# Start-up parameter loads: splitting the pre-norm weight from the SSD convolution parameters and moving the latter to the late parameter batch

A Trainium2 kernel in raw Bass, reviewed for correctness before it was run.

## The reference

~~~python
import math
import jax, jax.numpy as jnp
from jax import lax
import numpy as np
D_MODEL = 1024
BATCH = 1
SEQ = 512
DEPTH = 1
CHUNK = 64
EPS = 1e-6
ATTN_HEADS = 16
ATTN_KV_HEADS = 4
HEAD_DIM = 64
WINDOW = 128
WINDOW_CHUNKS = WINDOW // CHUNK
ROPE_THETA = 10000.0
Q_W = ATTN_HEADS * HEAD_DIM
KV_W = ATTN_KV_HEADS * HEAD_DIM
SSD_INNER = 2 * D_MODEL
SSD_HEAD_DIM = 64
SSD_HEADS = SSD_INNER // SSD_HEAD_DIM
SSD_GROUPS = 4
SSD_HPG = SSD_HEADS // SSD_GROUPS
SSD_STATE = 128
SSD_CONV = 4
BC_W = SSD_GROUPS * SSD_STATE
SSD_CONV_DIM = SSD_INNER + 2 * BC_W
D_FF = 2816
FFN_CONV = 3
IN_WIDTHS = (Q_W, KV_W, KV_W, SSD_INNER, SSD_CONV_DIM, SSD_HEADS, D_MODEL, D_MODEL)
D_IN = sum(IN_WIDTHS)
kernel_name = "hybrid_swa_sink_ssd_convffn_block"
def _split(a, widths):
    outs, start = [], 0
    for w in widths:
        outs.append(a[..., start:start + w])
        start += w
    return outs
def rmsnorm(x, w):
    xf = x.astype(jnp.float32)
    y = xf * lax.rsqrt(jnp.mean(xf * xf, axis=-1, keepdims=True) + EPS)
    return (y * w.astype(jnp.float32)).astype(x.dtype)
def causal_dwconv(x, w, b):
    k_w = w.shape[0]
    s = x.shape[1]
    xp = jnp.pad(x, ((0, 0), (k_w - 1, 0), (0, 0)))
    out = b
    for k in range(k_w):
        out = out + xp[:, k:k + s] * w[k]
    return out
def rope(x, positions):
    half = HEAD_DIM // 2
    inv = 1.0 / (ROPE_THETA ** (jnp.arange(half, dtype=jnp.float32) * (2.0 / HEAD_DIM)))
    ang = positions.astype(jnp.float32)[..., None] * inv
    cos = jnp.cos(ang)[:, :, None, :]
    sin = jnp.sin(ang)[:, :, None, :]
    xf = x.astype(jnp.float32)
    x1, x2 = xf[..., :half], xf[..., half:]
    return jnp.concatenate([x1 * cos - x2 * sin, x2 * cos + x1 * sin], axis=-1).astype(x.dtype)
def banded_sink_attention(q, k, v, sinks):
    b, s = q.shape[:2]
    n_c = s // CHUNK
    rep = ATTN_HEADS // ATTN_KV_HEADS
    qc = q.reshape(b, n_c, CHUNK, ATTN_KV_HEADS, rep, HEAD_DIM)
    kc = k.reshape(b, n_c, CHUNK, ATTN_KV_HEADS, HEAD_DIM)
    vc = v.reshape(b, n_c, CHUNK, ATTN_KV_HEADS, HEAD_DIM)
    shifts = list(range(WINDOW_CHUNKS - 1, -1, -1))
    def band(t):
        return jnp.concatenate(
            [jnp.pad(t, ((0, 0), (sh, 0), (0, 0), (0, 0), (0, 0)))[:, :n_c] for sh in shifts], axis=2)
    kb, vb = band(kc), band(vc)
    key_shift = jnp.repeat(jnp.arange(WINDOW_CHUNKS - 1, -1, -1), CHUNK)
    valid = jnp.arange(n_c)[:, None] >= key_shift[None, :]
    scores = jnp.einsum('bcqgrd,bckgd->bcgrqk', qc, kb,
                        preferred_element_type=jnp.float32) * (1.0 / math.sqrt(HEAD_DIM))
    scores = jnp.where(valid[None, :, None, None, None, :], scores, -jnp.inf)
    sink = jnp.broadcast_to(sinks.astype(jnp.float32).reshape(1, 1, ATTN_KV_HEADS, rep, 1, 1),
                            scores.shape[:-1] + (1,))
    probs = jax.nn.softmax(jnp.concatenate([scores, sink], axis=-1), axis=-1)[..., :-1]
    out = jnp.einsum('bcgrqk,bckgd->bcqgrd', probs.astype(v.dtype), vb)
    return out.reshape(b, s, ATTN_HEADS * HEAD_DIM)
def ssd_mixer(z, xbc, dt_raw, conv_w, conv_b, dt_bias, a_log, d_skip, norm_w):
    b, s = z.shape[:2]
    n_c = s // CHUNK
    f32 = jnp.float32
    xbc = jax.nn.silu(causal_dwconv(xbc, conv_w, conv_b))
    xs, bm, cm = _split(xbc, (SSD_INNER, BC_W, BC_W))
    x = xs.astype(f32).reshape(b, n_c, CHUNK, SSD_GROUPS, SSD_HPG, SSD_HEAD_DIM)
    bm = bm.astype(f32).reshape(b, n_c, CHUNK, SSD_GROUPS, SSD_STATE)
    cm = cm.astype(f32).reshape(b, n_c, CHUNK, SSD_GROUPS, SSD_STATE)
    dt = jax.nn.softplus(dt_raw.astype(f32) + dt_bias.astype(f32))
    dt = dt.reshape(b, n_c, CHUNK, SSD_GROUPS, SSD_HPG)
    a = -jnp.exp(a_log.astype(f32)).reshape(SSD_GROUPS, SSD_HPG)
    a_dt = jnp.transpose(dt * a, (0, 3, 4, 1, 2))
    a_cs = jnp.cumsum(a_dt, axis=-1)
    xdt = x * dt[..., None]
    tri = jnp.tril(jnp.ones((CHUNK, CHUNK), dtype=bool))
    seg = a_cs[..., :, None] - a_cs[..., None, :]
    lmat = jnp.exp(jnp.where(tri, seg, -jnp.inf))
    cb = jnp.einsum('bclgn,bcsgn->bgcls', cm, bm)
    y_diag = jnp.einsum('bgjcls,bcsgjp->bclgjp', cb[:, :, None] * lmat, xdt)
    decay_states = jnp.transpose(jnp.exp(a_cs[..., -1:] - a_cs), (0, 3, 4, 1, 2))
    states = jnp.einsum('bcsgn,bcsgjp->bcgjpn', bm, xdt * decay_states[..., None])
    chunk_decay = jnp.exp(a_cs[..., -1])
    def step(carry, inp):
        st, dec = inp
        return carry * dec[..., None, None] + st, carry
    init = jnp.zeros((b, SSD_GROUPS, SSD_HPG, SSD_HEAD_DIM, SSD_STATE), f32)
    _, prev = lax.scan(step, init, (jnp.moveaxis(states, 1, 0), jnp.moveaxis(chunk_decay, 3, 0)))
    y_off = jnp.einsum('bclgn,cbgjpn->bclgjp', cm, prev)
    y_off = y_off * jnp.transpose(jnp.exp(a_cs), (0, 3, 4, 1, 2))[..., None]
    y = y_diag + y_off + x * d_skip.astype(f32).reshape(SSD_GROUPS, SSD_HPG)[:, :, None]
    y = y.reshape(b, s, SSD_INNER) * jax.nn.silu(z.astype(f32))
    yg = y.reshape(b, s, SSD_GROUPS, SSD_INNER // SSD_GROUPS)
    yg = yg * lax.rsqrt(jnp.mean(yg * yg, axis=-1, keepdims=True) + EPS)
    return (yg.reshape(b, s, SSD_INNER) * norm_w.astype(f32)).astype(z.dtype)
def setup_inputs(seed: int = 0) -> dict:
    key = jax.random.key(seed)
    ks = jax.random.split(key, 24)
    nrm = lambda k, shape, scale: jax.random.normal(k, shape, jnp.float32) * scale
    gain = lambda k, n: 1.0 + nrm(k, (DEPTH, n), 0.05)
    dt0 = jnp.exp(jax.random.uniform(ks[6], (DEPTH, SSD_HEADS), jnp.float32,
                                     math.log(1e-3), math.log(1e-1)))
    offsets = jax.random.randint(ks[1], (BATCH, 1), 0, 4096, dtype=jnp.int32)
    return {
        "x": nrm(ks[0], (BATCH, SEQ, D_MODEL), 1.0),
        "positions": offsets + jnp.arange(SEQ, dtype=jnp.int32)[None, :],
        "mix_pre_norm": gain(ks[2], D_MODEL),
        "w_in": nrm(ks[3], (DEPTH, D_MODEL, D_IN), D_MODEL ** -0.5),
        "attn_sinks": nrm(ks[4], (DEPTH, ATTN_HEADS), 0.5),
        "ssd_conv_w": nrm(ks[5], (DEPTH, SSD_CONV, SSD_CONV_DIM), SSD_CONV ** -0.5),
        "ssd_conv_b": nrm(ks[7], (DEPTH, SSD_CONV_DIM), 0.02),
        "ssd_dt_bias": dt0 + jnp.log(-jnp.expm1(-dt0)),
        "ssd_a_log": jnp.log(jax.random.uniform(ks[8], (DEPTH, SSD_HEADS), jnp.float32, 1.0, 16.0)),
        "ssd_d": 1.0 + nrm(ks[9], (DEPTH, SSD_HEADS), 0.05),
        "ssd_norm": gain(ks[10], SSD_INNER),
        "w_attn_out": nrm(ks[11], (DEPTH, Q_W, D_MODEL), Q_W ** -0.5),
        "w_ssd_out": nrm(ks[12], (DEPTH, SSD_INNER, D_MODEL), SSD_INNER ** -0.5),
        "w_out": nrm(ks[13], (DEPTH, D_MODEL, D_MODEL), D_MODEL ** -0.5),
        "mix_post_norm": gain(ks[14], D_MODEL),
        "ffn_pre_norm": gain(ks[15], D_MODEL),
        "w_up": nrm(ks[16], (DEPTH, D_MODEL, 2 * D_FF), D_MODEL ** -0.5),
        "ffn_conv_w": nrm(ks[17], (DEPTH, FFN_CONV, 2 * D_FF), FFN_CONV ** -0.5),
        "ffn_conv_b": nrm(ks[18], (DEPTH, 2 * D_FF), 0.02),
        "w_down": nrm(ks[19], (DEPTH, D_FF, D_MODEL), D_FF ** -0.5),
        "ffn_post_norm": gain(ks[20], D_MODEL),
    }
def reference(x, positions, mix_pre_norm, w_in, attn_sinks, ssd_conv_w, ssd_conv_b, ssd_dt_bias,
              ssd_a_log, ssd_d, ssd_norm, w_attn_out, w_ssd_out, w_out, mix_post_norm,
              ffn_pre_norm, w_up, ffn_conv_w, ffn_conv_b, w_down, ffn_post_norm):
    b, s, _ = x.shape
    h = x
    for l in range(DEPTH):
        u = rmsnorm(h, mix_pre_norm[l])
        proj = u @ w_in[l]
        q, k, v, z, xbc, dt_raw, g_a, g_b = _split(proj, IN_WIDTHS)
        q = rope(q.reshape(b, s, ATTN_HEADS, HEAD_DIM), positions)
        k = rope(k.reshape(b, s, ATTN_KV_HEADS, HEAD_DIM), positions)
        v = v.reshape(b, s, ATTN_KV_HEADS, HEAD_DIM)
        y_attn = banded_sink_attention(q, k, v, attn_sinks[l]) @ w_attn_out[l]
        y_ssd = ssd_mixer(z, xbc, dt_raw, ssd_conv_w[l], ssd_conv_b[l], ssd_dt_bias[l],
                          ssd_a_log[l], ssd_d[l], ssd_norm[l]) @ w_ssd_out[l]
        merged = jax.nn.sigmoid(g_a) * y_attn + jax.nn.sigmoid(g_b) * y_ssd
        h = h + rmsnorm(merged @ w_out[l], mix_post_norm[l])
        f = rmsnorm(h, ffn_pre_norm[l]) @ w_up[l]
        f = causal_dwconv(f, ffn_conv_w[l], ffn_conv_b[l])
        f_gate, f_val = _split(f, (D_FF, D_FF))
        f = (jax.nn.silu(f_gate) * f_val) @ w_down[l]
        h = h + rmsnorm(f, ffn_post_norm[l])
    return h
_drawn_inputs = setup_inputs
def setup_inputs(seed=0):
    import zlib
    import numpy as np
    out = dict(_drawn_inputs(seed))
    spreads = {}
    factors = {'attn_sinks': 8.0, 'ffn_conv_b': 3.464}
    for name, (base, spread) in spreads.items():
        noise = np.random.default_rng([zlib.crc32(name.encode()), seed]).standard_normal(out[name].shape)
        drawn = base * np.exp(spread * noise) if base else spread * noise
        out[name] = __import__('jax').numpy.asarray(drawn.astype(out[name].dtype))
    for name, factor in factors.items():
        out[name] = (out[name] * factor).astype(out[name].dtype)
    return out
~~~

## The kernel before

This version passed the check below.

Parts that the change does not touch are left out, as marked.

~~~python
from contextlib import ExitStack
import concourse.bass as bass
from concourse import mybir
F32 = mybir.dt.float32
F32R = mybir.dt.float32r
I32 = mybir.dt.int32
ALU = mybir.AluOpType
ACT = mybir.ActivationFunctionType
AX_X = mybir.AxisListType.X
P = 128
EPS = 1e-6
ROPE_THETA = 10000.0
MASKED = -1e30
MAGIC = 1.5 * 2.0 ** 23
TWO_PI = (6.28125, 1.9350051879882812e-03, 3.0199159819567529e-07)
PI = 3.1415925
def hybrid_block(nc, x, positions, mix_pre_norm, w_in, attn_sinks, ssd_conv_w, ssd_conv_b, ssd_dt_bias,
                 ssd_a_log, ssd_d, ssd_norm, w_attn_out, w_ssd_out, w_out, mix_post_norm,
                 ffn_pre_norm, w_up, ffn_conv_w, ffn_conv_b, w_down, ffn_post_norm, out):
    S, D = x.shape[1], x.shape[2]
    NT, KD = S // P, D // P
    NG = 4
    HD, QH = 64, 4
    SH = 8
    QW, KW = QH * HD, HD
    XW = SH * HD
    BLK = 2048
    QKV = QW + 2 * KW + SH
    HALF = HD // 2
    INNER, STATE_W = NG * XW, NG * P
    C_K = NG * QW
    C_V = C_K + NG * KW
    C_Z = C_V + NG * KW
    C_X = C_Z + INNER
    C_B = C_X + INNER
    C_C = C_B + STATE_W
    C_DT = C_C + STATE_W
    C_GA = C_DT + NG * SH
    C_GB = C_GA + D
    FF = w_down.shape[1]
    KF = FF // P
    XT = (INNER + 2 * STATE_W) // P
    KI = INNER // P
    TAPS = ssd_conv_w.shape[1]
    FTAPS = ffn_conv_w.shape[1]
    PER_G = 7
    NR1 = KI + KD + 2 * KF + FTAPS * 2 * KF - P
    N_C1 = PER_G * NG
    N_C2 = N_C1 + 2 * NG
    N_D = N_C2 + 3 * NG
    N_E = N_D + KD // 2
    N_F = N_E + KF
    w_in, w_at, w_so = w_in[0], w_attn_out[0], w_ssd_out[0]
    w_o, w_u, w_d = w_out[0], w_up[0], w_down[0]
    x2, out2 = x[0], out[0]
    ctx = ExitStack()
    with ctx:
        def sb(name, shape, dt=F32, where=ctx):
            return where.enter_context(nc.sbuf_tensor(name, shape, dt))
        def sem(name):
            return ctx.enter_context(nc.semaphore(name))
# ... lines 62 to 65 left out
        ulo = sb("ulo", [P, KD, S], F32R)
        oT = sb("oT", [P, KD, S])
        yT = sb("yT", [P, KI, S])
        ident = sb("ident", [P, P])
        par = sb("par", [P, 2, P])
        small = sb("small", [P, 64])
        fcw = sb("fcw", [P, FTAPS + 1, 2 * KF])
        fpar = sb("fpar", [P, 2, FTAPS + 1, 2])
        xin = yT[:, 0:8, :].rearrange("p a b -> p (a b)").rearrange("p (t d) -> p t d", t=NT)
        junk = yT[:, 8:16, :].rearrange("p a b -> p (a b)")
        gctx = ExitStack()
        prow = sb("prow", [P, 3, P], where=gctx)
        posi = sb("posi", [NT, P], I32, where=gctx)
        hp = sb("hp", [P, 3, NG * SH], where=gctx)
        sinks = sb("sinks", [P, NG * QH], where=gctx)
        hpg = sb("hpg", [P, 3, SH], where=gctx)
        sinkg = sb("sinkg", [P, QH], where=gctx)
        cwg = sb("cwg", [P, TAPS + 1, 6], where=gctx)
        inv = sb("inv", [P, HALF], where=gctx)
        cosT = sb("cosT", [P, NT, HALF], where=gctx)
        sinT = sb("sinT", [P, NT, 2, HALF], where=gctx)
        tri = sb("tri", [P, P], where=gctx)
        above_f = sb("above_f", [P, P], where=gctx)
        ones = sb("ones", [P, P], where=gctx)
        above = sb("above", [P, P], F32R, where=gctx)
# ... lines 91 to 133 left out
        ps = ctx.enter_context(nc.psum_tensor("ps", [P, 8, 512], F32))
        S_ = {}
# ... lines 136 to 162 left out
        TOK_BANK = (0, 1, 1, 7, 6)
        def loaded_by(i, q, per=PER_G):
            return 64 * (i * per + q // 2 + 1)
        @block.sync
        def _(sp):
            def put(n, pieces):
                if n >= 2:
                    sp.wait_ge(s["lo_done"], n - 1)
                for dst, src in pieces:
                    sp.dma_start(dst, src).then_inc(loaded[n % 2], 64 // len(pieces))
            def rows_of(w, k0, nk, c0, width):
                return w[k0 * P:(k0 + nk) * P, c0:c0 + width].rearrange("(k p) n -> p k n", p=P)
            for t in range(2):
                sp.dma_start(xin[:, t, :], x2[t * P:(t + 1) * P, :]).then_inc(x_in[t], 16)
            for k in range(TAPS):
                sp.dma_start(prow[k * XT:(k + 1) * XT, 0, :], ssd_conv_w[0, k].rearrange("(t c) -> t c", c=P)).then_inc(s["par_in"], 16)
            at = TAPS * XT
            for v in (ssd_conv_b[0], mix_pre_norm[0]):
                n = v.shape[0] // P
                sp.dma_start(prow[at:at + n, 0, :], v.rearrange("(t c) -> t c", c=P)).then_inc(s["par_in"], 16)
                at += n
            sp.dma_start(posi[:, :], positions[0].rearrange("(t c) -> t c", c=P)).then_inc(s["par_in"], 16)
            for t in range(2, NT):
                sp.dma_start(xin[:, t, :], x2[t * P:(t + 1) * P, :]).then_inc(x_in[t], 16)
            def late_parameters():
                rows = ffn_conv_w[0].rearrange("k (t c) -> (k t) c", c=P)
                sp.dma_start(prow[:, 2, :], rows[0:P]).then_inc(s["par2_in"], 16)
                at = 0
                for v in (ssd_norm[0], ffn_pre_norm[0], ffn_conv_b[0]):
                    n = v.shape[0] // P
                    sp.dma_start(prow[at:at + n, 1, :], v.rearrange("(t c) -> t c", c=P)).then_inc(s["par2_in"], 16)
                    at += n
                sp.dma_start(prow[at:at + FTAPS * 2 * KF - P, 1, :], rows[P:]).then_inc(s["par2_in"], 16)
            for g in range(NG):
                n = PER_G * g
                for h in range(2):
                    v = raw[(n + h) % 2][:, 0:4 * QKV].rearrange("p (k n) -> p k n", k=4)
                    put(n + h, [(v[:, :, 0:QW], rows_of(w_in, 4 * h, 4, g * QW, QW)),
# ... lines 201 to 205 left out
                if g == 0:
                    for j, v in enumerate((ssd_dt_bias, ssd_a_log, ssd_d)):
                        sp.dma_start(hp[:, j, :], v[0].partition_broadcast(P)).then_inc(s["consts_in"], 16)
                    sp.dma_start(sinks[:, :], attn_sinks[0].partition_broadcast(P)).then_inc(s["consts_in"], 16)
                v = raw[(n + 2) % 2].rearrange("p (k n) -> p k n", k=KD)
                put(n + 2, [(v[:, :, 0:P], rows_of(w_in, 0, KD, C_B + g * P, P)),
# ... lines 212 to 228 left out
            for b in range(KD // 2):
                put(N_D + b, [(raw[b % 2].rearrange("p (k n) -> p k n", k=2), rows_of(w_o, 2 * b, 2, 0, D))])
                if b == 0:
                    sp.wait_ge(s["split_lo"], KD + KI)
                    sp.dma_start(resid, x2.rearrange("(t p) d -> p t d", p=P)).then_inc(s["res_in"], 16)
                if b == KD // 2 - 1:
                    sp.wait_ge(s["mg_lo"], KD - 2)
                    sp.dma_start(normw[:, 0, :], mix_post_norm[0].partition_broadcast(P)).then_inc(s["res_in"], 16)
                    sp.dma_start(normw[:, 1, :], ffn_post_norm[0].partition_broadcast(P)).then_inc(s["res_in"], 16)
            for j in range(KF):
                put(N_E + j, [(wide(j % 2)[:, :, h * P:(h + 1) * P], rows_of(w_u, 0, KD, FF * h + P * j, P)) for h in range(2)])
            for b in range(KF // 2):
                put(N_F + b, [(raw[b % 2].rearrange("p (k n) -> p k n", k=2), rows_of(w_d, 2 * b, 2, 0, D))])
            for t in range(NT - 1):
                sp.wait_ge(s["e_ok"], t + 1)
                sp.dma_start(out2[t * P:(t + 1) * P, :], two(work[:, 2 * t:2 * t + 2, :])).then_inc(s["stored"], 16)
            for h in range(2):
                sp.wait_ge(s["e_ok"], NT + h)
                sp.dma_start(out2[S - P:S, 512 * h:512 * h + 512], work[:, 2 * NT - 2 + h, :]).then_inc(s["stored"], 16)
            sp.wait_ge(s["stored"], 16 * (NT + 1))
        @block.gpsimd
        def _(pool):
# ... lines 251 to 266 left out
            pool.affine_select(out=above_f[:, :], in_=above_f[:, :], compare_op=ALU.is_gt, fill=0.0, base=0,
                               pattern=[[-1, P]], channel_multiplier=1).then_inc(s["pool_c"], 1)
            def inverse_root(dst, ssum, scale, done):
                pool.tensor_scalar(dst, ssum, scale, EPS, ALU.mult, ALU.add).then_inc(s["pool_c"], 1)
                count[0] += 1
                pool.wait_ge(s["pool_c"], count[0])
                pool.tensor_tensor(dst, dst, small[:, 0:1], ALU.pow).then_inc(s[done], 1)
            count = [HALF + 3]
            def root_x(t):
# ... lines 276 to 280 left out
            NA = NT * HALF
            r3 = lambda a: a.rearrange("p (t k) -> p t k", t=NT)
            pool.wait_ge(s["posT_ok"], 1)
            link(pool.tensor_tensor(r3(w0[:, 0:NA]), small[:, 12:16].unsqueeze(2).to_broadcast([P, NT, HALF]),
                                    inv[:, :].unsqueeze(1).to_broadcast([P, NT, HALF]), ALU.mult))
# ... lines 286 to 301 left out
            def group(i, p):
                G = i * 2 + p
# ... lines 304 to 314 left out
                for t in range(NT):
                    T = G * NT + t
# ... lines 317 to 324 left out
                    pool.wait_ge(s["xdt_ok"], T + 1)
                    pool.tensor_tensor(view(xdtd), view(xdt), bc(dec[:, 0, t, :]), ALU.mult).then_inc(s["xdtd_ok"], 1)
                    pool.wait_ge(s["w_ok"], T)
                    pool.tensor_tensor(view(xd), x_tok[:, t, :].rearrange("p (h d) -> p h d", h=SH), bc(hpg[:, 2, :]),
# ... lines 329 to 334 left out
                    pool.wait_ge(s["yn_ok"], T)
                    pool.tensor_tensor(small[:, 17:18], small[:, 20:21], small[:, 0:1], ALU.pow).then_inc(s["yrstd"], 1)
            with pool.Fori(0, NG // 2) as i:
                group(i, 0)
# ... lines 339 to 357 left out
            link(pool.tensor_scalar(small[:, c:c + 1], small[:, 40 + NT:41 + NT], 1.0 / D, small[:, c:c + 1], ALU.mult, ALU.add))
            pool.tensor_tensor(small[:, c:c + 1], small[:, c:c + 1], small[:, 0:1], ALU.pow).then_inc(s["e_rstd"], 1)
        @block.scalar
        def _(act):
            def hi(sl, landed, n_next, width=BLK, into=None):
                act.wait_ge(loaded[sl], landed)
                if n_next is not None:
                    act.wait_ge(s["blk_done"], n_next)
                act.activation(whi[sl][:, 0:width] if into is None else into, raw[sl][:, 0:width], ACT.Copy).then_inc(s["hi_done"], 1)
            def square_x(t):
                act.wait_ge(x_in[t], 16)
                act.activation(junk[:, t * D:(t + 1) * D], xin[:, t, :], ACT.Square,
                               accum_out=small[:, 4 + t:5 + t]).then_inc(s["xsq"], 1)
            def u_hi(t):
                act.wait_ge(s["par_ok"], 2)
                act.wait_ge(s["u_plain"], t + 1)
                act.activation(uhi[:, :, t * P:(t + 1) * P], plain(t), ACT.Copy).then_inc(s["uhi_ok"], 1)
            square_x(0)
            square_x(1)
            act.wait_ge(s["parT_mm"], 2)
            NCP = (TAPS + 1) * XT
            act.activation(par[:, 0, NCP:P], ps[:, 7, NCP:P], ACT.Copy).then_inc(s["par_ok"], 1)
            act.activation(par[:, 0, 0:NCP], ps[:, 7, 0:NCP], ACT.Copy, scale=0.5).then_inc(s["par_ok"], 1)
            act.activation(small[:, 12:16], ps[:, 7, P:P + NT], ACT.Copy).then_inc(s["posT_ok"], 1)
            square_x(2)
            square_x(3)
            u_hi(0)
            hi(0, 64, None, 4 * QKV)
            u_hi(1)
            act.wait_ge(s["parT_mm"], 4)
            act.activation(par[:, 1, 0:KI], ps[:, 3, 0:KI], ACT.Copy, scale=0.5).then_inc(s["par_ok"], 1)
            act.activation(par[:, 1, KI:NR1], ps[:, 3, KI:NR1], ACT.Copy).then_inc(s["par_ok"], 1)
            act.activation(fcw[:, :, :].rearrange("p k t -> p (k t)")[:, 0:P], ps[:, 3, NR1:NR1 + P], ACT.Copy).then_inc(s["par_ok"], 1)
            u_hi(2)
            hi(1, 64, None, 4 * QKV)
            u_hi(3)
            act.wait_ge(s["ang_ok"], 1)
            act.activation(sinT[:, :, 1, :], tanh_c[:, 0, 0:NT * HALF].rearrange("p (t k) -> p t k", t=NT), ACT.Sin).then_inc(s["rope_tab"], 1)
            act.activation(cosT[:, :, :], tanh_c[:, 0, NT * HALF:2 * NT * HALF].rearrange("p (t k) -> p t k", t=NT), ACT.Sin).then_inc(s["rope_tab"], 1)
            act.wait_ge(s["consts_in"], 64)
            act.activation(hp[:, 1, :], hp[:, 1, :], ACT.Exp).then_inc(s["hp_ok"], 1)
            def group(i, p):
                G = i * 2 + p
# ... lines 401 to 403 left out
                def tap(f):
                    tile_done(act, G, f)
                    act.activation(conv[:, f, :], bank(4 + f % 4), ACT.Identity, scale=cwg[:, TAPS - 1, f:f + 1],
                                   bias=cwg[:, TAPS, f:f + 1]).then_inc(s["tapped"], 1)
                def tanh(f):
                    act.wait_ge(s["conv_ok"], G * 6 + (f + 1))
                    act.activation(tanh_c[:, f % 2, :], conv[:, f, :], ACT.Tanh).then_inc(s["tanhed"], 1)
                def turn_y(t, first_tile, b):
                    act.activation(yT[:, bass.ds(first_tile, 4), t * P:(t + 1) * P],
                                   bank(b).rearrange("p (f c) -> p f c", f=4), ACT.Copy).then_inc(s["yT_sb"], 1)
                def tok(f):
                    act.wait_ge(s["tok_mm"], G * 5 + (f + 1))
                    if f == 0:
                        act.activation(b_tok[:, :], bank(0), ACT.Copy).then_inc(s["tok_sb"], 1)
                    else:
                        act.activation(x_tok[:, :, (f - 1) * P:f * P], bank(TOK_BANK[f]).rearrange("p (t c) -> p t c", t=NT),
                                       ACT.Copy).then_inc(s["tok_sb"], 1)
                def build(t):
                    for h in range(SH):
                        act.activation(seg_hi[:, h // 4, (h % 4) * P:(h % 4 + 1) * P], tri[:, :], ACT.Copy,
                                       scale=adt_hi[:, t * SH + h:t * SH + h + 1].bitcast(F32)).then_inc(s["seg_hi_ok"], 1)
                act.wait_ge(s["u2_ok"], NT)
                act.wait_ge(s["yT_mm"], G * NT + 1)
                turn_y(NT - 1, i * 8 if p else i * (-8) + 12, 7)
                hi_next(1)
                for t in range(NT):
# ... lines 430 to 435 left out
                    vc = slice(QW + KW, QW + 2 * KW)
                    act.activation(va[0:64, t, :], ps[0:64, t, vc], ACT.Copy).then_inc(s["va_ok"], 1)
                    act.activation(va[64:128, t + 1, :], ps[64:128, t, vc], ACT.Copy).then_inc(s["va_ok"], 1)
                    act.activation(qkv_sb[:, t, :], bank(t, QKV), ACT.Copy).then_inc(s["qkv_sb"], 1)
                hi_next(2)
                act.wait_ge(s["params_ok"], G * 5 + 5)
                act.wait_ge(s["y_mm"], G * NT)
                tap(0)
                act.wait_ge(s["dtabs"], G + 1)
                act.activation(dtw[:, 2, :], dtw[:, 1, :], ACT.Exp, scale=-1.0).then_inc(s["dtexp"], 1)
                tap(1)
                tanh(0)
# ... lines 448 to 459 left out
                for j in range(3):
                    act.wait_ge(s["qkT_mm"], G * 3 + (j + 1))
                    act.activation(qT[:, j, :] if j < 2 else kT[:, :], bank(j), ACT.Copy,
                                   scale=HD ** -0.5 if j < 2 else 1.0).then_inc(s["qkT_sb"], 1)
                act.wait_ge(s["decay_mm"], G + 1)
                act.activation(dec[:, :, :, :].rearrange("p a t h -> p (a t h)"), bank(3, 3 * NT * SH), ACT.Exp).then_inc(s["decay_ok"], 1)
# ... lines 466 to 468 left out
                for t in range(NT):
                    T = G * NT + t
# ... lines 471 to 499 left out
                    act.wait_ge(s["wsq"], T)
                    act.activation(tanh_z[:, :], bank(t % 2), ACT.Tanh, scale=0.5).then_inc(s["ztanh"], 1)
                    if t:
                        act.wait_ge(s["yT_mm"], G * NT + (t + 1))
                        turn_y(t - 1, G * 4, 3)
                    act.wait_ge(s["pT_mm"], T + 1)
                    act.activation(pT[:, :, :].rearrange("p h l -> p (h l)"), bank(4), ACT.Copy).then_inc(s["pT_sb"], 1)
                    act.wait_ge(s["o_mm"], T + 1)
                    act.activation(oT[:, bass.ds(G * 2, 2), t * P:(t + 1) * P],
                                   bank(4, 2 * P).rearrange("p (f c) -> p f c", f=2), ACT.Copy, scale=0.5).then_inc(s["o_sb"], 1)
                    act.wait_ge(s["w_ok"], T + 1)
                    act.activation(tanh_z[:, :], yv[:, :], ACT.Square, accum_out=small[:, 16:17]).then_inc(s["wsq"], 1)
                hi_next(7, BLK if p else 4 * QKV)
            with act.Fori(0, NG // 2) as i:
# ... lines 514 to 516 left out
            for k in range(KD):
                act.activation(rhi[:, KD + k, :], oT[:, k, :], ACT.Copy).then_inc(s["split_hi"], 1)
            act.wait_ge(s["yT_mm"], NG * NT + 1)
            act.activation(yT[:, KI - 4:KI, (NT - 1) * P:S], bank(7).rearrange("p (f c) -> p f c", f=4), ACT.Copy).then_inc(s["yT_sb"], 1)
            SN = 0
            for k in range(KD):
                act.activation(rhi[:, k, :], yT[:, k, :], ACT.Copy, scale=par[:, 1, SN + k:SN + k + 1]).then_inc(s["split_hi"], 1)
            def gate_a(i, first=False):
# ... lines 525 to 527 left out
                for m in range(2):
# ... lines 529 to 532 left out
                    act.wait_ge(s["at_ok"], i * 2)
                    act.activation(tga[m], bank(m), ACT.Tanh, scale=0.5).then_inc(s["ga_tanh"], 1)
                hi(0, 64 * (i + (N_C1 // 2 + 2)), n + 1)
            gate_a(0, True)
# ... lines 537 to 540 left out
            for k in range(KD, KI):
                act.activation(rhi[:, k, :], yT[:, k, :], ACT.Copy, scale=par[:, 1, SN + k:SN + k + 1]).then_inc(s["split_hi"], 1)
            with act.Fori(0, NG // 2) as i:
                for q in range(6):
# ... lines 545 to 547 left out
                    if j == 0:
                        for m in range(2):
# ... lines 550 to 553 left out
                            act.wait_ge(s["so_ok"], i * 4 + 2 * r)
                            act.activation(tga[m], bank(4 + m), ACT.Tanh, scale=0.5).then_inc(s["gb_tanh"], 1)
            act.wait_ge(s["blk_done"], N_D - 2)
            for k in range(KD):
                act.wait_ge(s["so_ok"], k + 1)
                act.activation(uhi[:, k, :], oT[:, k, :], ACT.Copy).then_inc(s["mg_hi"], 1)
            def hi_of(n):
                hi(n % 2, 64 * (n // 2 + 1), n - 1)
            def h_hi(t):
                act.wait_ge(s["h_plain"], t + 1)
                act.activation(uhi[:, :, t * P:(t + 1) * P], plain(t), ACT.Copy).then_inc(s["h_hi"], 1)
            def out_square(t):
                if t < NT - 1:
# ... lines 567 to 571 left out
                act.activation(squares[0], two(ps[:, 2 * t:2 * t + 2, :]), ACT.Square,
                               accum_out=small[:, 24 + t:25 + t]).then_inc(s["d_sq"], 1)
            def h_square(t):
                act.wait_ge(s["d_h"], t + 1)
                if t:
                    act.wait_ge(s["h_sq"], t)
                act.activation(squares[1], resid[:, t, :], ACT.Square,
                               accum_out=small[:, 32 + t:33 + t]).then_inc(s["h_sq"], 1)
            def h_norm(t):
                act.wait_ge(s["h_rstd"], t + 1)
                act.activation(two(work[:, 2 * t:2 * t + 2, :]), resid[:, t, :], ACT.Copy,
                               scale=small[:, 36 + t:37 + t]).then_inc(s["hn_ok"], 1)
            for b in range(1, KD // 2):
                hi_of(N_D + b)
# ... lines 586 to 605 left out
            def up(i, first=False):
                for q in range(2):
                    n = i * 2 + (N_E + q)
                    J = i * 2 + q
# ... lines 610 to 622 left out
                    act.wait_ge(s["f_ok"], J + 1)
                    act.activation(rhi[:, bass.ds(J, 1), :], work[:, 3:4, :], ACT.Copy).then_inc(s["fhi_ok"], 1)
            up(0, True)
            with act.Fori(1, KF // 2) as i:
# ... lines 627 to 629 left out
            for t in range(NT - 1):
# ... lines 631 to 633 left out
                act.activation(squares[0], two(ps[:, 2 * t:2 * t + 2, :]), ACT.Square,
                               accum_out=small[:, 40 + t:41 + t]).then_inc(s["e_sq"], 1)
            for h in range(2):
                if h == 0:
# ... lines 638 to 640 left out
                act.activation(squares[1][:, 512 * h:512 * h + 512], bank(2 * NT - 2 + h), ACT.Square,
                               accum_out=small[:, 39 + NT + h:40 + NT + h]).then_inc(s["e_sq"], 1)
        @block.vector
        def _(dve):
# ... lines 645 to 647 left out
                ins.then_inc(s["dve_chain"], 1)
                dve.wait_ge(s["dve_chain"], links["base"] + links["n"])
            def lo(sl, done, width=BLK, h=None, into=None):
                dve.wait_ge(s["hi_done"], done)
                h = whi[sl][:, 0:width] if h is None else h
                dve.tensor_tensor(wlo[sl][:, 0:width] if into is None else into, raw[sl][:, 0:width], h.bitcast(F32),
                                  ALU.subtract).then_inc(s["lo_done"], 1)
            def heads(a, n, w):
                return a.unsqueeze(2).to_broadcast([P, n, w])
            dve.wait_ge(s["pool_c"], HALF + 3)
            link(dve.tensor_copy(above[:, :], above_f[:, :]))
            link(dve.memset(yv[:, :], 0.0))
            dve.wait_ge(s["par_in"], 16 * 7)
            link(dve.tensor_copy(rtmp[0:NT, 0:P], posi[:, :]))
            def weigh(t, turned, weight, done):
                dve.wait_ge(s[turned], t + 1)
                dve.tensor_tensor(plain(t), two(ps[:, 2 * t:2 * t + 2, :]).rearrange("p (k c) -> p k c", k=KD),
                                  weight.unsqueeze(2).to_broadcast([P, KD, P]), ALU.mult).then_inc(s[done], 1)
            def rest(t, hi_name, done, n=KD):
                dve.wait_ge(s[hi_name], t + 1)
                c = slice(t * P, (t + 1) * P)
                dve.tensor_tensor(ulo[:, 0:n, c], plain(t)[:, 0:n, :], uhi[:, 0:n, c].bitcast(F32), ALU.subtract).then_inc(s[done], 1)
            def scale_x(t):
                dve.wait_ge(s["rstd"], t + 1)
                dve.tensor_scalar(xin[:, t, :], xin[:, t, :], small[:, 8 + t:9 + t], None, ALU.mult).then_inc(s["xn"], 1)
            def weigh_x(t):
                dve.wait_ge(s["par_ok"], 1)
                weigh(t, "xT_mm", par[:, 0, (TAPS + 1) * XT:(TAPS + 1) * XT + KD], "u_plain")
            def rest_x(t):
                rest(t, "uhi_ok", "u_ok", KD // 2)
            scale_x(0)
            scale_x(1)
            weigh_x(0)
            scale_x(2)
            scale_x(3)
            weigh_x(1)
            rest_x(0)
            lo(0, 1, 4 * QKV)
            weigh_x(2)
            rest_x(1)
# ... lines 688 to 690 left out
            lo(1, 2, 4 * QKV)
            dve.wait_ge(s["par_ok"], 5)
            fl = fcw[:, :, :].rearrange("p k t -> p (k t)")
            nb = KI + KD
# ... lines 695 to 702 left out
            def group(i, p):
                G = i * 2 + p
# ... lines 705 to 710 left out
                        sh = TAPS - 1 - k
                        ins = dve.scalar_tensor_tensor(out=conv[:, f, sh:], in0=ps[:, 4 + f % 4, 0:S - sh],
                                                       scalar=cwg[:, k, f:f + 1], in1=conv[:, f, sh:], op0=ALU.mult, op1=ALU.add)
                        if k:
                            link(ins)
                        else:
                            ins.then_inc(s["conv_ok"], 1)
                def silu(f):
                    dve.wait_ge(s["tanhed"], G * 6 + (f + 1))
                    dve.scalar_tensor_tensor(out=conv[:, f, :], in0=tanh_c[:, f % 2, :], scalar=1.0, in1=conv[:, f, :],
                                             op0=ALU.add, op1=ALU.mult).then_inc(s["silu_ok"], 1)
                dve.wait_ge(s["xd_ok"], G * NT)
                cw = par[:, 0, 0:(TAPS + 1) * XT].rearrange("p (k t) -> p k t", k=TAPS + 1)
                dve.tensor_copy(cwg[:, :, 2:6], cw[:, :, bass.ds(G * 4, 4)]).then_inc(s["params_ok"], 1)
                dve.tensor_copy(cwg[:, :, 0:1], cw[:, :, bass.ds(G + INNER // P, 1)]).then_inc(s["params_ok"], 1)
                dve.tensor_copy(cwg[:, :, 1:2], cw[:, :, bass.ds(G + (INNER + STATE_W) // P, 1)]).then_inc(s["params_ok"], 1)
                dve.tensor_copy(hpg[:, :, :], hp[:, :, bass.ds(G * SH, SH)]).then_inc(s["params_ok"], 1)
                dve.tensor_copy(sinkg[:, :].rearrange("p (a b) -> p a b", a=2),
                                sinks[:, bass.ds(G * QH, QH)].rearrange("p (b a) -> p a b", a=2)).then_inc(s["params_ok"], 1)
                dve.wait_ge(s["params_ok"], G * 5 + 5)
                lo_next(1)
                for t in range(NT):
                    dve.wait_ge(s["qkv_sb"], G * NT + (t + 1))
                    if t == 0:
                        dve.wait_ge(s["qkT_mm"], G * 3)
# ... lines 736 to 784 left out
                def norm_y(T):
                    dve.wait_ge(s["yrstd"], T + 1)
                    dve.tensor_scalar(yv[:, :], yv[:, :], small[:, 17:18], 0.5, ALU.mult, ALU.mult).then_inc(s["yn_ok"], 1)
                for t in range(NT):
                    T = G * NT + t
# ... lines 790 to 798 left out
                    def times_dt():
                        dve.wait_ge(s["y_mm"], T)
                        if t == 0:
                            dve.wait_ge(s["tok_sb"], G * 5 + 5)
                        dve.tensor_tensor(h8(xdt[:, :]), h8(x_tok[:, t, :]), heads(dt_s[:, t, :], SH, HD), ALU.mult).then_inc(s["xdt_ok"], 1)
                    if t == 0:
                        mask_decays(range(2))
# ... lines 806 to 949 left out
            UP_LINKS = 2 * 4
            def up(i, first=False):
                links["n"], links["base"] = 0, i * UP_LINKS + before
                for q in range(2):
                    J = i * 2 + q
# ... lines 955 to 1000 left out
        def _(pe):
            def tiles(w, k):
                return w.rearrange("p (k n) -> p k n", k=k)
            def features(b, sl, m, acts, first=True, last=True, span=slice(0, S), split=None):
                hi_, lo_ = (tiles(w, KD) for w in split or (whi[sl][:, :], wlo[sl][:, :]))
                for k in range(KD):
# ... lines 1007 to 1011 left out
                return ins
            def tokens(o, ah, al, wh, wl, first, last):
                pe.matmul(o, ah, wh, start=first, stop=False)
                pe.matmul(o, al, wh, start=False, stop=False)
                return pe.matmul(o, ah, wl, start=False, stop=last)
            def u(k):
                return uhi[:, k, :], ulo[:, k, :]
            def turn_tile(t, src, done):
                for k in range(KD):
                    ins = pe.transpose(ps[:, 2 * t + k // 4, (k % 4) * P:(k % 4 + 1) * P], src[:, k * P:(k + 1) * P], ident[:, :])
                ins.then_inc(s[done], 1)
            pe.wait_ge(s["pool_c"], HALF + 1)
            pe.wait_ge(s["par_in"], 16 * 7)
            pe.transpose(ps[:, 7, 0:P], prow[:, 0, :], ident[:, :]).then_inc(s["parT_mm"], 1)
            pe.wait_ge(s["dve_chain"], 3)
            pe.transpose(ps[:, 7, P:P + NT], rtmp[0:NT, 0:P], ident[0:NT, 0:NT]).then_inc(s["parT_mm"], 1)
            for t in range(NT):
                pe.wait_ge(s["xn"], t + 1)
                if t == NT - 1:
                    pe.wait_ge(s["par_ok"], 2)
                    pe.wait_ge(s["posT_ok"], 1)
                turn_tile(t, xin[:, t, :], "xT_mm")
            pe.wait_ge(s["par2_in"], 16 * 5)
            pe.wait_ge(s["u_plain"], 2)
            pe.transpose(ps[:, 3, 0:NR1], prow[0:NR1, 1, :], ident[0:NR1, 0:NR1]).then_inc(s["parT_mm"], 1)
            pe.transpose(ps[:, 3, NR1:NR1 + P], prow[:, 2, :], ident[:, :]).then_inc(s["parT_mm"], 1)
            def turn_y(b):
                for f in range(4):
                    ins = pe.transpose(ps[:, b, f * P:(f + 1) * P], yv[:, f * P:(f + 1) * P], ident[:, :])
                ins.then_inc(s["yT_mm"], 1)
            def group(i, p):
                G = i * 2 + p
                Q0 = PER_G * p
                def block_ready(j):
                    pe.wait_ge(s["lo_done"], G * PER_G + (j + 1))
                    return (Q0 + j) % 2
                pe.wait_ge(s["yT_sb"], G * NT)
                for h in range(2):
                    sl = block_ready(h)
                    wh, wl = (w[sl][:, 0:4 * QKV].rearrange("p (k n) -> p k n", k=4) for w in (whi, wlo))
                    for t in range(NT):
# ... lines 1053 to 1056 left out
                        if h == 0 and t == NT - 1:
                            pe.wait_ge(s["par_ok"], 5)
                        for k in range(4):
                            ins = tokens(bank(t, QKV), uhi[:, 4 * h + k, c], ulo[:, 4 * h + k, c], wh[:, k, :], wl[:, k, :],
# ... lines 1061 to 1110 left out
                for t in range(NT):
                    T = G * NT + t
                    c = slice(t * P, (t + 1) * P)
                    def sums(t):
                        T = G * NT + t
# ... lines 1116 to 1121 left out
                        for q in range(2):
                            pe.wait_ge(s["seg_hi_ok"], T * SH + 4 * (q + 1))
                            pe.wait_ge(s["seg_lo_ok"], T * 2 + (q + 1))
                            pe.matmul(bank(2 + q), above[:, :], seg_hi[:, q, :], start=True, stop=False)
                            pe.matmul(bank(2 + q), above[:, :], seg_lo[:, q, :], start=False, stop=True).then_inc(s["seg_mm"], 1)
                    if t != 1:
                        sums(t)
# ... lines 1129 to 1131 left out
                    else:
                        pe.wait_ge(s["y_done"], T)
                    pe.matmul(bank(6, P), conv[:, 0, c], conv[:, 1, c], start=True, stop=True).then_inc(s["cb_mm"], 1)
                    def scores():
                        pe.wait_ge(s["qkT_sb"], G * 3 + 3)
# ... lines 1137 to 1179 left out
                        z_tile()
                        pe.wait_ge(s["lexp"], T * 2 + 2)
                        pe.wait_ge(s["yn_ok"], T)
                        turn_y(3)
                        turn_p()
                    pe.wait_ge(s["m_ok"], T * 2 + 2)
                    pe.wait_ge(s["xdt_ok"], T + 1)
                    if t:
                        pe.wait_ge(s["st_ok"], G * (NT - 1) + t)
                        pe.matmul(bank(6), conv[:, 1, c], state[:, :], start=True, stop=True)
                        pe.wait_ge(s["smx"], T + 1)
                    for h in range(SH):
                        w = HD
                        ins = pe.matmul(ps[:, 5 if t else 6, h * HD:h * HD + w], decay_m[:, h, :], xdt[:, h * HD:h * HD + w], start=True, stop=True)
                    ins.then_inc(s["y_mm"], 1)
                    if t == 0:
                        sums(1)
                        turn_p()
                    if t < NT - 1:
                        pe.wait_ge(s["xdtd_ok"], T + 1)
                        if t:
                            pe.wait_ge(s["st_ok"], G * (NT - 1) + t)
                        else:
                            pe.wait_ge(s["tok_sb"], G * 5 + 5)
                        pe.matmul(bank(7), b_tok[:, c], xdtd[:, :], start=True, stop=True).then_inc(s["st_mm"], 1)
                    pe.wait_ge(s["pT_sb"], T + 1)
                    pe.wait_ge(s["va_ok"], T * 2 + 2)
# ... lines 1207 to 1244 left out
            with pe.Fori(0, NG // 2) as i:
                for q in range(6):
# ... lines 1247 to 1252 left out
                    elif j == 1:
                        pe.wait_ge(s["so_ok"], i * 4 + 2 * r)
                        y = lambda k: (rhi[:, k, :], rlo[:, k, :])
                        features(6, q % 2, 0, y, True, False)
                        features(7, q % 2, 1, y, True, False).then_inc(s["blk_done"], 1)
                    else:
                        pe.wait_ge(s["split_lo"], KD + KI)
                        y = lambda k: (rhi[:, KD + k, :], rlo[:, KD + k, :])
                        features(6, q % 2, 0, y, False, True).then_inc(s["so_mm"], 1)
                        features(7, q % 2, 1, y, False, True).then_inc(s["blk_done"], 1)
            def all_tokens(n, n0, acts_hi, acts_lo, tile_ok, bank_ok, done, between=lambda t, b: None):
                def part(b, k, t, halves=range(2)):
# ... lines 1265 to 1326 left out
            def up(i):
                for q in range(2):
                    J = i * 2 + q
# ... lines 1330 to 1343 left out
PAIR_LINKS = 150
_INS = ['x', 'positions', 'mix_pre_norm', 'w_in', 'attn_sinks', 'ssd_conv_w', 'ssd_conv_b', 'ssd_dt_bias',
        'ssd_a_log', 'ssd_d', 'ssd_norm', 'w_attn_out', 'w_ssd_out', 'w_out', 'mix_post_norm',
        'ffn_pre_norm', 'w_up', 'ffn_conv_w', 'ffn_conv_b', 'w_down', 'ffn_post_norm']
def kernel(**inputs):
# ... lines 1349 to 1354 left out
    for name in _INS:
        a = _np.ascontiguousarray(inputs[name])
        arrays[f"in_{name}_dram"] = a
        args.append(nc.dram_tensor(f"in_{name}_dram", a.shape, _mybir.dt.from_np(a.dtype), kind="ExternalInput").ap())
    shape = tuple(inputs["x"].shape)
    args.append(nc.dram_tensor("out_0_dram", shape, _mybir.dt.float32, kind="ExternalOutput").ap())
# ... lines 1361 to 1364 left out
~~~

## The change

The first normalised tile of `x` needs only the pre-norm weight and the positions, so those two are now the only small loads between the first two tiles of `x` and the last two. The pre-norm weight gets its own buffer, `nrow`, and its own small transpose into bank 7. The SSD convolution weights and bias load with the other late parameters and are transposed into free columns of bank 3. The semaphore thresholds follow, and a column slice in the SSD output matmul is written more plainly.

~~~diff
--- before.py
+++ after.py
@@ -41,8 +41,9 @@
     KF = FF // P
     XT = (INNER + 2 * STATE_W) // P
     KI = INNER // P
     TAPS = ssd_conv_w.shape[1]
+    NCP = (TAPS + 1) * XT
     FTAPS = ffn_conv_w.shape[1]
     PER_G = 7
     NR1 = KI + KD + 2 * KF + FTAPS * 2 * KF - P
     N_C1 = PER_G * NG
@@ -74,8 +75,9 @@
         xin = yT[:, 0:8, :].rearrange("p a b -> p (a b)").rearrange("p (t d) -> p t d", t=NT)
         junk = yT[:, 8:16, :].rearrange("p a b -> p (a b)")
         gctx = ExitStack()
         prow = sb("prow", [P, 3, P], where=gctx)
+        nrow = sb("nrow", [KD, P], where=gctx)
         posi = sb("posi", [NT, P], I32, where=gctx)
         hp = sb("hp", [P, 3, NG * SH], where=gctx)
         sinks = sb("sinks", [P, NG * QH], where=gctx)
         hpg = sb("hpg", [P, 3, SH], where=gctx)
@@ -173,19 +175,16 @@
             def rows_of(w, k0, nk, c0, width):
                 return w[k0 * P:(k0 + nk) * P, c0:c0 + width].rearrange("(k p) n -> p k n", p=P)
             for t in range(2):
                 sp.dma_start(xin[:, t, :], x2[t * P:(t + 1) * P, :]).then_inc(x_in[t], 16)
-            for k in range(TAPS):
-                sp.dma_start(prow[k * XT:(k + 1) * XT, 0, :], ssd_conv_w[0, k].rearrange("(t c) -> t c", c=P)).then_inc(s["par_in"], 16)
-            at = TAPS * XT
-            for v in (ssd_conv_b[0], mix_pre_norm[0]):
-                n = v.shape[0] // P
-                sp.dma_start(prow[at:at + n, 0, :], v.rearrange("(t c) -> t c", c=P)).then_inc(s["par_in"], 16)
-                at += n
+            sp.dma_start(nrow[:, :], mix_pre_norm[0].rearrange("(t c) -> t c", c=P)).then_inc(s["par_in"], 16)
             sp.dma_start(posi[:, :], positions[0].rearrange("(t c) -> t c", c=P)).then_inc(s["par_in"], 16)
             for t in range(2, NT):
                 sp.dma_start(xin[:, t, :], x2[t * P:(t + 1) * P, :]).then_inc(x_in[t], 16)
             def late_parameters():
+                for k in range(TAPS):
+                    sp.dma_start(prow[k * XT:(k + 1) * XT, 0, :], ssd_conv_w[0, k].rearrange("(t c) -> t c", c=P)).then_inc(s["par2_in"], 16)
+                sp.dma_start(prow[TAPS * XT:NCP, 0, :], ssd_conv_b[0].rearrange("(t c) -> t c", c=P)).then_inc(s["par2_in"], 16)
                 rows = ffn_conv_w[0].rearrange("k (t c) -> (k t) c", c=P)
                 sp.dma_start(prow[:, 2, :], rows[0:P]).then_inc(s["par2_in"], 16)
                 at = 0
                 for v in (ssd_norm[0], ffn_pre_norm[0], ffn_conv_b[0]):
@@ -368,24 +367,23 @@
                 act.wait_ge(x_in[t], 16)
                 act.activation(junk[:, t * D:(t + 1) * D], xin[:, t, :], ACT.Square,
                                accum_out=small[:, 4 + t:5 + t]).then_inc(s["xsq"], 1)
             def u_hi(t):
-                act.wait_ge(s["par_ok"], 2)
+                act.wait_ge(s["par_ok"], 1)
                 act.wait_ge(s["u_plain"], t + 1)
                 act.activation(uhi[:, :, t * P:(t + 1) * P], plain(t), ACT.Copy).then_inc(s["uhi_ok"], 1)
             square_x(0)
             square_x(1)
             act.wait_ge(s["parT_mm"], 2)
-            NCP = (TAPS + 1) * XT
-            act.activation(par[:, 0, NCP:P], ps[:, 7, NCP:P], ACT.Copy).then_inc(s["par_ok"], 1)
-            act.activation(par[:, 0, 0:NCP], ps[:, 7, 0:NCP], ACT.Copy, scale=0.5).then_inc(s["par_ok"], 1)
-            act.activation(small[:, 12:16], ps[:, 7, P:P + NT], ACT.Copy).then_inc(s["posT_ok"], 1)
+            act.activation(par[:, 0, NCP:NCP + KD], ps[:, 7, 0:KD], ACT.Copy).then_inc(s["par_ok"], 1)
+            act.activation(small[:, 12:16], ps[:, 7, KD:KD + NT], ACT.Copy).then_inc(s["posT_ok"], 1)
             square_x(2)
             square_x(3)
             u_hi(0)
             hi(0, 64, None, 4 * QKV)
             u_hi(1)
-            act.wait_ge(s["parT_mm"], 4)
+            act.wait_ge(s["parT_mm"], 5)
+            act.activation(par[:, 0, 0:NCP], ps[:, 3, NR1 + P:NR1 + P + NCP], ACT.Copy, scale=0.5).then_inc(s["par_ok"], 1)
             act.activation(par[:, 1, 0:KI], ps[:, 3, 0:KI], ACT.Copy, scale=0.5).then_inc(s["par_ok"], 1)
             act.activation(par[:, 1, KI:NR1], ps[:, 3, KI:NR1], ACT.Copy).then_inc(s["par_ok"], 1)
             act.activation(fcw[:, :, :].rearrange("p k t -> p (k t)")[:, 0:P], ps[:, 3, NR1:NR1 + P], ACT.Copy).then_inc(s["par_ok"], 1)
             u_hi(2)
@@ -656,9 +654,9 @@
                 return a.unsqueeze(2).to_broadcast([P, n, w])
             dve.wait_ge(s["pool_c"], HALF + 3)
             link(dve.tensor_copy(above[:, :], above_f[:, :]))
             link(dve.memset(yv[:, :], 0.0))
-            dve.wait_ge(s["par_in"], 16 * 7)
+            dve.wait_ge(s["par_in"], 16 * 2)
             link(dve.tensor_copy(rtmp[0:NT, 0:P], posi[:, :]))
             def weigh(t, turned, weight, done):
                 dve.wait_ge(s[turned], t + 1)
                 dve.tensor_tensor(plain(t), two(ps[:, 2 * t:2 * t + 2, :]).rearrange("p (k c) -> p k c", k=KD),
@@ -671,9 +669,9 @@
                 dve.wait_ge(s["rstd"], t + 1)
                 dve.tensor_scalar(xin[:, t, :], xin[:, t, :], small[:, 8 + t:9 + t], None, ALU.mult).then_inc(s["xn"], 1)
             def weigh_x(t):
                 dve.wait_ge(s["par_ok"], 1)
-                weigh(t, "xT_mm", par[:, 0, (TAPS + 1) * XT:(TAPS + 1) * XT + KD], "u_plain")
+                weigh(t, "xT_mm", par[:, 0, NCP:NCP + KD], "u_plain")
             def rest_x(t):
                 rest(t, "uhi_ok", "u_ok", KD // 2)
             scale_x(0)
             scale_x(1)
@@ -719,9 +717,9 @@
                     dve.wait_ge(s["tanhed"], G * 6 + (f + 1))
                     dve.scalar_tensor_tensor(out=conv[:, f, :], in0=tanh_c[:, f % 2, :], scalar=1.0, in1=conv[:, f, :],
                                              op0=ALU.add, op1=ALU.mult).then_inc(s["silu_ok"], 1)
                 dve.wait_ge(s["xd_ok"], G * NT)
-                cw = par[:, 0, 0:(TAPS + 1) * XT].rearrange("p (k t) -> p k t", k=TAPS + 1)
+                cw = par[:, 0, 0:NCP].rearrange("p (k t) -> p k t", k=TAPS + 1)
                 dve.tensor_copy(cwg[:, :, 2:6], cw[:, :, bass.ds(G * 4, 4)]).then_inc(s["params_ok"], 1)
                 dve.tensor_copy(cwg[:, :, 0:1], cw[:, :, bass.ds(G + INNER // P, 1)]).then_inc(s["params_ok"], 1)
                 dve.tensor_copy(cwg[:, :, 1:2], cw[:, :, bass.ds(G + (INNER + STATE_W) // P, 1)]).then_inc(s["params_ok"], 1)
                 dve.tensor_copy(hpg[:, :, :], hp[:, :, bass.ds(G * SH, SH)]).then_inc(s["params_ok"], 1)
@@ -1020,22 +1018,23 @@
                 for k in range(KD):
                     ins = pe.transpose(ps[:, 2 * t + k // 4, (k % 4) * P:(k % 4 + 1) * P], src[:, k * P:(k + 1) * P], ident[:, :])
                 ins.then_inc(s[done], 1)
             pe.wait_ge(s["pool_c"], HALF + 1)
-            pe.wait_ge(s["par_in"], 16 * 7)
-            pe.transpose(ps[:, 7, 0:P], prow[:, 0, :], ident[:, :]).then_inc(s["parT_mm"], 1)
+            pe.wait_ge(s["par_in"], 16 * 2)
+            pe.transpose(ps[:, 7, 0:KD], nrow[:, :], ident[0:KD, 0:KD]).then_inc(s["parT_mm"], 1)
             pe.wait_ge(s["dve_chain"], 3)
-            pe.transpose(ps[:, 7, P:P + NT], rtmp[0:NT, 0:P], ident[0:NT, 0:NT]).then_inc(s["parT_mm"], 1)
+            pe.transpose(ps[:, 7, KD:KD + NT], rtmp[0:NT, 0:P], ident[0:NT, 0:NT]).then_inc(s["parT_mm"], 1)
             for t in range(NT):
                 pe.wait_ge(s["xn"], t + 1)
                 if t == NT - 1:
-                    pe.wait_ge(s["par_ok"], 2)
+                    pe.wait_ge(s["par_ok"], 1)
                     pe.wait_ge(s["posT_ok"], 1)
                 turn_tile(t, xin[:, t, :], "xT_mm")
-            pe.wait_ge(s["par2_in"], 16 * 5)
+            pe.wait_ge(s["par2_in"], 16 * 10)
             pe.wait_ge(s["u_plain"], 2)
             pe.transpose(ps[:, 3, 0:NR1], prow[0:NR1, 1, :], ident[0:NR1, 0:NR1]).then_inc(s["parT_mm"], 1)
             pe.transpose(ps[:, 3, NR1:NR1 + P], prow[:, 2, :], ident[:, :]).then_inc(s["parT_mm"], 1)
+            pe.transpose(ps[:, 3, NR1 + P:NR1 + P + NCP], prow[0:NCP, 0, :], ident[0:NCP, 0:NCP]).then_inc(s["parT_mm"], 1)
             def turn_y(b):
                 for f in range(4):
                     ins = pe.transpose(ps[:, b, f * P:(f + 1) * P], yv[:, f * P:(f + 1) * P], ident[:, :])
                 ins.then_inc(s["yT_mm"], 1)
@@ -1188,10 +1187,10 @@
                         pe.wait_ge(s["st_ok"], G * (NT - 1) + t)
                         pe.matmul(bank(6), conv[:, 1, c], state[:, :], start=True, stop=True)
                         pe.wait_ge(s["smx"], T + 1)
                     for h in range(SH):
-                        w = HD
-                        ins = pe.matmul(ps[:, 5 if t else 6, h * HD:h * HD + w], decay_m[:, h, :], xdt[:, h * HD:h * HD + w], start=True, stop=True)
+                        c_ = slice(h * HD, (h + 1) * HD)
+                        ins = pe.matmul(ps[:, 5 if t else 6, c_], decay_m[:, h, :], xdt[:, c_], start=True, stop=True)
                     ins.then_inc(s["y_mm"], 1)
                     if t == 0:
                         sums(1)
                         turn_p()
~~~

## The check

The check is the build for the chip, then a run in the instruction-level simulator with its race detector on. The run must end, and the outputs must be finite and agree with the reference within bounds. The ways it can end:

A. it passes
B. a data race: two accesses to the same memory (SBUF, PSUM or DRAM) that nothing orders, a PSUM bank conflict among them
C. a semaphore race: a wait that different increments can meet, or an increment or clear that is not ordered with a wait and can change what the wait sees
D. deadlock or hang: instructions wait on each other for ever, whether the build finds the cycle, the simulator stops, or the run times out
E. NaN or inf turns up in an output or on the way
F. wrong values: finite, but they differ from the reference by more than the check allows
G. a read of memory that was never written or still holds another tile's data, or an access out of bounds
H. the build refuses the kernel: no space, an operand or instruction that the hardware rules do not allow, or a check of the builder such as low-precision accumulation
I. the chip stops the program with an error

## The review, before the run

The sizes that matter are P=128, KD=8, NT=4, XT=24 and TAPS=4. They give NCP=5·24=120, and with KI=16, KF=22 and FTAPS=3 they give NR1=16+8+44+132−128=72.

**Load counts.** `par_in` now gets two DMAs of 16, for `nrow` and `posi`. Both visible waiters, on DVE and PE, ask for `16 * 2`, which is the whole total. `par2_in` had 1+3+1=5 DMAs and gains TAPS+1=5. PE waits for `16 * 10`, again the total, so no wait can be met by a subset of the loads. A waiter in an omitted line still asking for the old `par_in` count would hang. However, the visible users of `posi` and of both parameter staging buffers all go through PE and DVE.

**`par_ok`.** ACT used to increment it 2+3 times and now does so 1+4 times, so it still ends at 5.
- The first increment covers `par[:, 0, NCP:NCP + KD]`, which is what `weigh_x` reads after its wait for 1.
- The convolution columns `par[:, 0, 0:NCP]` come with increment 2. DVE reads them through `cw` in `group`, after `dve.wait_ge(s["par_ok"], 5)`.
- ACT may write columns 0:120 while DVE reads 120:128. The bytes are disjoint, and the old code allowed the same overlap.
- `u_hi` waits for 1 instead of 2. It reads `plain(t)`, guarded by `u_plain`, and does not read `par`.

**Bank 7.** PE writes columns 0:8 and 8:12, and ACT reads both after `parT_mm` reaches 2. `turn_tile(3)` overwrites banks 6 and 7. It waits for `par_ok` 1 and `posT_ok` 1, which are the completions of exactly those two ACT reads. Lowering that wait from 2 to 1 is right, because the second `par_ok` read is now of bank 3.

**Bank 3.** The three transposes fill columns 0:72, 72:200 and 200:320, inside 512 fp32. PE waits for `u_plain` 2 first, so DVE has finished reading banks 2 and 3. ACT waits for `parT_mm` 5, so PE has finished before the four reads. Group 0 writes bank 3 only after `pe.wait_ge(s["par_ok"], 5)`, which covers all four. DVE's remaining `weigh_x` reads are of banks 4 to 7.

**Hang.** ACT waits for `parT_mm` 5 where it waited for 4. PE gets there once `u_plain` is 2 and the late DMAs have landed. DVE's `weigh_x(1)` needs no ACT work after that wait, and `late_parameters` is called from the same place. No new cycle appears.

**Shapes and unwritten data.** `nrow` is [8,128], filled whole, and transposed with `ident[0:KD, 0:KD]` into [128,8]. `prow[0:NCP, 0, :]` has its 96 weight rows and 24 bias rows loaded. Rows 120:128 of that plane are no longer written, but nothing visible reads them. The 0.5 factor on weights and bias is kept and the pre-norm copy has none, as before.

**SSD matmul.** `c_` gives the same columns as `h * HD:h * HD + w` and does not shadow the tile slice `c`.

**SBUF.** This place deserves the least trust. `nrow` takes 512 bytes on every partition. The visible buffers, with `raw`, `whi`, `wlo` and `uhi`, come to about 130 KiB before `gctx`. The group buffers add to that. The Trainium skill's SBUF page puts the usable space near 208 KiB, so room is not certain.

The insertion also moves later `gctx` buffers by 512 bytes under whatever is allocated once `gctx` closes. ACT writes `rhi[:, KD + k, :]` while `yv` may still be read for the last tile. A moved boundary could therefore create an overlap that did not exist before. That needs an unlucky boundary, and 512 bytes keeps every alignment.

Chances: A 88%, B 3%, C 1%, D 2%, E 0.5%, F 1%, G 0.5%, H 3.5%, I 0.5%.

Forecast: A.

## The result

The version passed the check.

## Which parts matter

Each of these was run through the same check:

- the change without its part at lines 177 to 188 (from `for k in range(TAPS):`) of the kernel before: failed with a semaphore race ("SemaphoreRace: DVE (I-1815) waits for semaphore $105 par_in >= 32, which can be met by SP (I-54) (incremented it to 16), SP (I-55) (incremented it to 32) and also by SP (I-59) (incremented it to 96), SP (I-60) (incremented it to 112): on hardware the wait may pass after either.")
- the change without its part at lines 372 to 387 (from `act.wait_ge(s["par_ok"], 2)`) of the kernel before: read memory that it had not written, or went out of bounds ("RuntimeError: Attempt to read data for psum tensor ps (id: 1) accessed memory that's uninitialized")
- the change without its part at lines 1031 to 1193 (from `pe.wait_ge(s["par_ok"], 2)`) of the kernel before: deadlocked ("DeadlockException: Deadlock detected! / simulate(): machine quiescent with 18 timeline(s) still parked — deadlock: /   core 0 I-1842: parked on SemWait { wait: SyncWait { sync_type: semaphore, id: 119, ant_name: Some("xT_mm"), wait_mode: sem_ge_imm, wait_value: Some(4), wait_reg: None }, receive_overhead_ns: 7 }")

## Why

The change moves loads between two semaphores, moves transposes between two PSUM banks and moves one ACT copy later. The version passed, and three runs with a part left out show where it would have broken.

**Load counts.** `par_in` now receives two DMAs, for `nrow` and `posi`, and both printed waits ask for `16 * 2`. That is the whole total, so no subset of the loads can meet it. With the old loads on SP and the new waits, seven DMAs raise the semaphore to 112. The run then failed with a semaphore race on "par_in >= 32". In that variant `nrow` would also never have been loaded, but the race was reported first. `par2_in` receives 4 + 1 + 1 + 3 + 1 = 10 DMAs, and PE waits for `16 * 10`. A wait left at `16 * 5` would be the same kind of subset wait; alone, this was not run.

**Bank 7.** PE now writes columns 0:8 and 8:12 only, and ACT reads the same ranges after `parT_mm` reaches 2. With the old ACT part, the first copy reads `ps[:, 7, NCP:P]`, columns 120:128, which no transpose has written by then. That run stopped on uninitialized memory in `ps`. `turn_tile` for the last tile overwrites banks 6 and 7, and waits first for `par_ok` 1 and `posT_ok` 1, the ends of the two bank 7 reads.

**The moved `par_ok` increment.** The second increment used to be a bank 7 read early on ACT. It is now a bank 3 read behind `act.wait_ge(s["parT_mm"], 5)`, so every wait for 2 that precedes that point had to drop to 1.

In PE's code order, the wait before the last `turn_tile` stands ahead of the transposes that raise `parT_mm` past 2. In ACT's code order, the wait for `parT_mm` 5 stands ahead of the second `par_ok` increment. With the PE wait left at 2, PE waits for ACT's increment and ACT waits for PE's transposes.

The run with the PE part left out deadlocked. The one printed waiter wants `xT_mm` 4, which the last `turn_tile` would give, so PE had not completed it. The same left-out part also drops the third late transpose, so `parT_mm` could reach only 4. That lies after the blocked point and was not needed for this deadlock. By count it would hang ACT on its own; not run.

`u_hi` had to drop too. `u_hi(0)` precedes the second increment on ACT itself, so a wait for 2 there would stop ACT on its own later work. Not run alone.

**Bank 3.** The transposes fill 0:72, 72:200 and 200:320 of 512 columns. PE waits for `u_plain` 2 before them, so DVE has read banks 2 and 3. ACT reads after all three, and PE rewrites the bank in the first group only after `pe.wait_ge(s["par_ok"], 5)`. ACT's 1 + 4 increments end at 5.

**Unwritten rows.** Rows 120:128 of `prow[:, 0, :]` are no longer loaded. The new transpose takes `prow[0:NCP, 0, :]` and leaves them out. Keeping all 128 rows would have read them unwritten; not run.

**Not settled.** Each left-out part bundles several lines, so the runs do not show every line to be needed. The `c_` rewrite shares a part with the PE waits and names the same columns as before. The call of `late_parameters` is in lines left out. That SBUF still fits rests on the pass alone.

## On a chip

The Trainium skill's PSUM page says a chip does not arbitrate two engines on one bank and quadrant, so banks 3 and 7 rest on the semaphores in the code holding under real timing. Whether loading the pre-norm weight first shortens the start-up was not shown by any run.

## The review in hindsight

The forecast was right. The deciding step was to follow `par_ok` through its new order: "it still ends at 5", and "Lowering that wait from 2 to 1 is right, because the second `par_ok` read is now of bank 3." The pass agrees with this, and the deadlock with the PE part left out shows that the lower wait was also needed.

Checking that each wait asks for the whole total of its DMAs was the other sound step. The run with the old loads failed on exactly that, a wait for 32 on a semaphore that reached 112.

SBUF space and a moved `gctx` boundary were named as the least trusted place. The buffer list is incomplete there, so the doubt was fair, and the pass closes it for the build and the simulated run. One thing could have been added: the lower waits in `u_hi` and before the last `turn_tile` were justified only as safe, although both were also necessary, since each would otherwise have waited for an increment that could not come before it.

## What to carry to other kernels

When work is moved later on one engine, list every wait on the semaphore it increments and place each one before or after the new increment in code order. A wait that now stands ahead of it can close a cycle, as the left-out PE part did.

When DMAs move between semaphores, check that no wait can be met by different sets of the DMAs on that semaphore; a wait for the total of all that can have been issued by then is safe. A smaller value can be met by the wrong loads, which the race detector reported here. When a PSUM layout moves, change the writer's and reader's columns together.
